# A change to a kernel

A Trainium2 kernel in raw Bass. Each change is traced through the code before it is run; then its result is given, and at the end why.

## The inputs

From the reference program:

~~~python
D_MODEL = 1024
BATCH = 1
SEQ = 512
DEPTH = 2
CONF_WIDTH = 512
CONF_KERNEL = 31
SC_WIDTH = 512
SC_KERNEL = 3
MLA_HEADS = 8
QK_NOPE = 64
QK_ROPE = 32
V_HEAD = 64
Q_LORA = 384
KV_LORA = 256
MLA_WIDTH = MLA_HEADS * V_HEAD
ROPE_THETA = 10000.0
Q_BLOCK = 128
N_BRANCH = 3
LN_EPS = 1e-5
RMS_EPS = 1e-6
DEEPNORM_ALPHA = (2 * DEPTH) ** 0.25
DEEPNORM_BETA = (8 * DEPTH) ** -0.25
ADA_SCALE = 0.5
IN_SIZES = (2 * CONF_WIDTH, CONF_WIDTH, 3 * SC_WIDTH, SC_WIDTH, Q_LORA, KV_LORA, QK_ROPE, MLA_WIDTH, N_BRANCH * D_MODEL)
D_IN = 2 * CONF_WIDTH + CONF_WIDTH + 3 * SC_WIDTH + SC_WIDTH + Q_LORA + KV_LORA + QK_ROPE + MLA_WIDTH + N_BRANCH * D_MODEL
CTX_LEN = 256
GRID_W = 64
N_MIXERS = 2
EXPAND = 2
D_INNER = EXPAND * D_MODEL
MLSTM_HEADS = 4
MLSTM_HEAD_DIM = D_INNER // MLSTM_HEADS
CHUNK = 64
CONV_K = 3
FOURIER_GROUPS = 8
FOURIER_GROUP_DIM = D_INNER // FOURIER_GROUPS
N_MLSTM_LAYERS = (DEPTH + 1) // 2
N_FOURIER_LAYERS = DEPTH // 2
EPS = 1e-6
H = MLSTM_HEADS
def setup_inputs(seed=0):
    out = dict(first_inputs(seed))
    for name, value in second_inputs(seed + 1).items():
        if name != "x":
            out[name + "_2"] = value
    return out
def setup_inputs(seed=0):
    import zlib
    import numpy as np
    out = dict(_drawn_inputs(seed))
    spreads = {}
    factors = {'b_ada': 8.0,
     'conv_a_w': 2.808,
     'conv_a_b': 8.0,
     'ln_a_g': 8.0,
     'ln_a_b': 8.0,
     'q_norm_g': 8.0,
     'kv_norm_g': 8.0,
     'w_uq': 8.0,
     'w_ukv': 4.372,
     'w_c_out': 4.558,
     'm_conv_b_2': 3.446,
     'm_b_i_2': 8.0}
    for name, (base, spread) in spreads.items():
        noise = np.random.default_rng([zlib.crc32(name.encode()), seed]).standard_normal(out[name].shape)
        drawn = base * np.exp(spread * noise) if base else spread * noise
        out[name] = __import__('jax').numpy.asarray(drawn.astype(out[name].dtype))
    for name, factor in factors.items():
        out[name] = (out[name] * factor).astype(out[name].dtype)
    return out
~~~

## The kernel

This version passes the check below. Parts that the changes do not touch are left out, as marked.

~~~python
from contextlib import ExitStack
import numpy as np
import concourse.bass as bass
from concourse import mybir
F32 = mybir.dt.float32
F32R = mybir.dt.float32r
I32 = mybir.dt.int32
ACT = mybir.ActivationFunctionType
ALU = mybir.AluOpType
AX = mybir.AxisListType.X
D = 1024
KT = D // 128
S = 512
# ... lines 14 to 31 left out
FG = 8
FD = E2 // FG
# ... lines 34 to 41 left out
ADA_PARTS = 3 * D // S
# ... lines 43 to 67 left out
class Count:
# ... lines 69 to 76 left out
    def also(self, *label):
        assert label not in self.at, label
        self.at[label] = self.n
    def when(self, *label):
        return self.known[label] if self.known is not None else 1
def program(nc, io, known):
    ctx = ExitStack()
    with ctx:
# ... lines 85 to 89 left out
        def sem(name):
            return ctx.enter_context(nc.semaphore(name))
        KB = 1024
# ... lines 93 to 131 left out
        ada = at(o_small + 384, [128, 5, 3 * KT])
# ... lines 133 to 142 left out
        banks = [ctx.enter_context(nc.psum_tensor(f"bank{i}", [128, 512], F32)) for i in range(8)]
        x_park = nc.dram_tensor("x_park", [KT, 128, S], F32, kind="Internal").ap()
        pe_done, act_done, dve_done = sem("pe_done"), sem("act_done"), sem("dve_done")
        weights_hi, weights_lo = sem("weights_hi"), sem("weights_lo")
# ... lines 147 to 155 left out
        ctx_x = at(100 * KB, [128, KT, CTX])
        ctx_tmp = [at((108 + i) * KB, [128, CTX]) for i in range(5)]
        kH, kL = at(124 * KB, [128, NC, SEQ], F32R), at(136 * KB, [128, NC, SEQ], F32R)
        qH, qL = at(148 * KB, [128, NC, S], F32R), at(156 * KB, [128, NC, S], F32R)
        qcH, qcL = at(164 * KB, [128, CTX], F32R), at(165 * KB, [128, CTX], F32R)
        xm_f = [at((166 + 3 * i) * KB, [128, SEQ]) for i in range(2)]
        xmH, xmL = at(172 * KB, [128, SEQ], F32R), at(175 * KB, [128, SEQ], F32R)
        grid_pad = at(178 * KB, [128, GR + 2, GW + 2])
        line_pad = at(178 * KB + 2688, [128, CTX + 2])
        c_acc = [at((182 + 3 * i) * KB, [128, SEQ]) for i in range(2)]
        gate_w = at(188 * KB, [128, 3 * NC, 128], F32R)
        c_sig = at(194 * KB, [128, SEQ])
        g_in, g_z, g_e, g_lf, g_one = (at(o * KB, [128, SEQ]) for o in (172, 175, 178, 188, 191))
        g_F = [at((100 + 3 * i) * KB, [128, SEQ]) for i in range(2)]
        g_M = [at((106 + 3 * i) * KB, [128, SEQ]) for i in range(2)]
        g_m = [at((112 + 3 * i) * KB, [128, SEQ]) for i in range(2)]
        g_Mb = at(96 * KB, [128, SEQ])
        xm_t = at(84 * KB, [128, NC, SEQ])
        y_a = at(84 * KB, [128, NC, S])
        vH, vL = at(96 * KB, [128, 6, DH], F32R), at(108 * KB, [128, 6, DH], F32R)
        s_t = at(120 * KB, [128, 4, SEQ])
        y_b = at(132 * KB, [128, NC, S])
        g_row = at(140 * KB, [128, 2, SEQ])
        w_dir = at(146 * KB, [128, 2, SEQ])
        p_sum = at(152 * KB, [128, SEQ])
        ptH, ptL = at(155 * KB, [128, SEQ], F32R), at(158 * KB, [128, SEQ], F32R)
        g_G = at(o_acc, [128, SEQ])
        s_f = at(o_acc, [128, SEQ])
        h_c = at(164 * KB, [128, 4, DH])
        yH, yL = at(172 * KB, [128, NC, S], F32R), at(180 * KB, [128, NC, S], F32R)
        t2 = [at((188 + 2 * i) * KB, [128, S]) for i in range(4)]
        mask_b = at(R_C, [128, 128])
        m_cols = at(R_C + 512, [128, 4, 4, 8])
        h_st, h_mv = at(R_C + 1024, [128, 6]), at(R_C + 1056, [128, 4, 2])
        h_sd, den = at(R_C + 1088, [128, 4]), at(R_C + 1120, [128, 4])
        fyH, fyL = at(84 * KB, [128, 16, S], F32R), at(116 * KB, [128, 16, S], F32R)
        d_raw = at(84 * KB, [128, 2 * 256 + 8 * HP])
        dft1H, dft1L = at(148 * KB, [128, 2, 256], F32R), at(150 * KB, [128, 2, 256], F32R)
        dft2H, dft2L = at(152 * KB, [128, 8, HP], F32R), at(152 * KB + 8256, [128, 8, HP], F32R)
        F0 = 152 * KB + 16512
        f_uH, f_uL = at(F0, [128, 2, S], F32R), at(F0 + 4 * KB, [128, 2, S], F32R)
        f_yH, f_yL = at(F0 + 8 * KB, [128, 4, 256], F32R), at(F0 + 12 * KB, [128, 4, 256], F32R)
        f_b = at(F0 + 16 * KB, [128, HP])
        f_t = at(F0 + 16 * KB + 1056, [128, 2, S])
        f_rstd = at(F0 + 16 * KB + 1056, [128, S])
        f_s = [at(F0 + 20 * KB + 1056 + 2 * KB * i, [128, S]) for i in range(2)]
        assert F0 + 24 * KB + 1056 <= R_C + T
        xm_park = nc.dram_tensor("xm_park", [MH, NC, 128, SEQ], F32, kind="Internal").ap()
        xc_park = nc.dram_tensor("xc_park", [MH, NC, 128, S], F32, kind="Internal").ap()
        s_park = nc.dram_tensor("s_park", [MH, 4, 128, SEQ], F32, kind="Internal").ap()
        ctx_landed, dft_landed, mask_landed = sem("ctx_landed"), sem("dft_landed"), sem("mask_landed")
        xm_parked, xc_parked = ([sem(f"{n}_parked{i}") for i in range(2)] for n in ("xm", "xc"))
        s_parked, xc_low = sem("s_parked"), sem("xc_low")
        xm_back, xc_back, s_back = sem("xm_back"), sem("xc_back"), sem("s_back")
        A_STORED = [("x", 0, 0), ("gates", 0), ("x", 0, 1), ("x", 0, 2), ("x", 0, 3)]
        for h in range(MH):
            A_STORED += [("x", h + 1, 0)] if h + 1 < MH else []
            A_STORED += [("q", h, 0), ("q", h, 1), ("k", h, 0), ("k", h, 1)]
            A_STORED += [("gates", h + 1)] + [("x", h + 1, c) for c in (1, 2, 3)] if h + 1 < MH else []
        A_ORDER = [("gates", 0), *(("x", 0, c) for c in range(NC))]
        for h in range(MH):
            more = h + 1 < MH
            queries, keys = [("q", h, 0), ("q", h, 1)], [("k", h, 0), ("k", h, 1)]
            ahead = [("x", h + 1, c) for c in ((1,) if h else (1, 2))] if more else []
            A_ORDER += [("x", h + 1, 0)] if more else []
            A_ORDER += ahead + queries + keys if h == 0 else queries + ahead + keys
            A_ORDER += ([("x", h + 1, 2), ("gates", h + 1), ("x", h + 1, 3)] if h else [("x", 1, 3), ("gates", 1)]) if more else []
        AB = {key: BASE_A + i for i, key in enumerate(A_ORDER)}
        A_SOURCE = [BASE_A + A_STORED.index(key) for key in A_ORDER]
        def B_Z(h): return BASE_B + PER_HEAD_B * h
        def B_W(h): return BASE_B + PER_HEAD_B * h + 8
        def B_FU(g): return BASE_F + (4 * g - 2 if g else 0)
        def B_FZ(g): return BASE_F + 4 * g + (4 if g + 1 < FG else 2)
        B_FO = BASE_F + 4 * FG
        F_BANK = (2, 3, 7)
        PAIR_A, PAIR_B, PAIR_C = (0, 2), (1, 3), (4, 5)
        QUERY_BANK = (PAIR_A, PAIR_B, PAIR_C, PAIR_A)
        KEY_BANK = (PAIR_B, PAIR_A)
        S_BANK = (PAIR_B, PAIR_A)
        def X_BANK(h, c): return (PAIR_A, PAIR_B, PAIR_C, PAIR_A)[c] if h == 0 else PAIR_B if (h, c) == (1, 1) else PAIR_C
# ... lines 236 to 241 stand in the diff
        P, A, Dn = cp.when, ca.when, cd.when
        def V(name, l=0, j=0, n=1):
            return vec[:, VEC[name, l] + j:VEC[name, l] + j + n]
        block = ctx.enter_context(nc.Block())
        def B_QL(l): return PER_LAYER * l
        def B_KVL(l): return PER_LAYER * l + 3
        def B_KR(l): return PER_LAYER * l + 5
        def B_UQ(l): return PER_LAYER * l + 6
        def B_UKV(l): return PER_LAYER * l + 9
        def B_A(l): return PER_LAYER * l + 11
        def B_B(l): return PER_LAYER * l + 19
        def B_AG(l): return PER_LAYER * l + 35
        def B_CG(l): return PER_LAYER * l + 39
        def B_Y(l): return PER_LAYER * l + 43
        def B_O(l): return PER_LAYER * l + 79
        UNITS = [(i, h) for i in range(4) for h in range(HEADS)]
        def units_of(step): return 0 if step == 0 else 1 if step < 23 else 2 if step < 28 else 0
        ADA_PAIR = [[(1, 0, 1), (3, 1, 4)], [(2, 1, 2), (2, 2, 3)]]
        ADA_STEPS = sorted([*range(12), *range(0, 12, 3)])
        ADA_LATE, ADA_FEW, ADA_DENSE = 39, 12, 49
        ADA_AT = ADA_STEPS + [ADA_LATE + m * (ADA_DENSE - ADA_LATE) // ADA_FEW for m in range(ADA_FEW)]
        ADA_AT += [ADA_DENSE + m * 27 // (16 * (ADA_PARTS - 1) - ADA_FEW) for m in range(16 * (ADA_PARTS - 1) - ADA_FEW)]
        ADA_COLUMNS = {15: 0, **{ADA_AT[16 * g + 15] + 3: g for g in range(1, ADA_PARTS)}}
        def ada_block(l, g, n):
            return g * 16 + n if l == 0 else 96 + g * 8 + n // 2
        UKV_BLOCKS = [B_UKV(l) + k for l in range(L1) for k in range(2)]
        def by_head(raw): return raw[:].rearrange("p (h t c) -> p h t c", h=HEADS, t=2)
        @block.sync
        def _(sp):
            def first_ada(k):
                sp.dma_start(ada_first[k][:], io["w_ada"][2 * k:2 * k + 2].rearrange("t p c -> p t c")).then_inc(ada_first_landed[k], 16)
            sp.dma_start(c_in[:], io["c_cols"]).then_inc(c_landed, 16)
            first_ada(1)
            first_ada(3)
            for r in range(RING):
                sp.dma_start(w_raw[r][:], io["blocks"][r]).then_inc(raw_landed[r], 16)
            sp.dma_start(vec[:], io["vectors"]).then_inc(vec_landed, 16)
            first_ada(9)
            first_ada(11)
            for j in range(KT // 2, KT):
                sp.dma_start(x[:, j, :], io["x"][j]).then_inc(x_landed[1], 16)
            for k in (4, 12, 5, 13, 6, 14, 7):
                first_ada(k)
            sp.wait_ge(dve_done, Dn("ada_first", 0))
            first_ada(15)
            sp.dma_start(ident[:], io["ident"]).then_inc(consts_landed, 16)
            sp.dma_start(mask[:], io["causal"]).then_inc(consts_landed, 16)
            for k in range(2):
                sp.dma_start(ada_raw[k][:], io["w_ada"][48 + k]).then_inc(ada_landed[k], 16)
            for k in range(16, 24):
                first_ada(k)
            def load_block(b, slot):
                sp.wait_ge(weights_lo, b + 1)
                sp.dma_start(w_raw[slot][:], io["blocks"][b + RING]).then_inc(raw_landed[slot], 16)
            def load_products(l, at):
                for m in range(16 * ADA_PARTS):
                    k = ada_block(l, *divmod(m, 16))
                    if ADA_AT[m] == at and (l == 0 or m % 2) and k + 2 < 144:
                        sp.wait_ge(ada_sums, 96 * l + m + 1)
                        sp.dma_start(ada_raw[k % 2][:], io["w_ada"][48 + k + 2]).then_inc(ada_landed[k % 2], 16)
            for l in range(L1):
                first, last = PER_LAYER * l, PER_LAYER * (l + 1)
                for b in range(first, first + 12):
                    load_block(b, b % RING)
                    load_products(l, b - first)
                with sp.Fori((first + 12) // RING, (first + ADA_LATE) // RING) as i:
                    for r in range(RING):
                        load_block(i * RING + r, r)
                for b in range(first + ADA_LATE, min(last, BASE_A - RING)):
                    load_block(b, b % RING)
                    load_products(l, b - first)
            for n, source in enumerate(A_SOURCE):
                b = BASE_A - RING + n
                sp.wait_ge(weights_lo, b + 1)
                sp.dma_start(w_raw[b % RING][:], io["blocks"][source]).then_inc(raw_landed[b % RING], 16)
            with sp.Fori(BASE_B // RING - 1, NBLOCKS // RING - 1) as i:
                for r in range(RING):
                    load_block(i * RING + r, r)
        @block.gpsimd
        def _(pool):
            def low_part(b, slot):
# ... lines 323 to 326 left out
                low.then_inc(weights_lo, 1)
            def key_value_low(b):
# ... lines 329 to 334 left out
                low.then_inc(weights_lo, 1)
# ... lines 336 to 360 left out
        @block.scalar
        def _(act):
            split = [0]
            def split_to(n):
                while split[0] < min(n, NBLOCKS):
# ... lines 366 to 369 left out
                    elif b >= RING:
                        act.wait_ge(pe_done, P("block", b - RING))
# ... lines 372 to 399 left out
            def u_high(l, j):
                act.wait_ge(dve_done, Dn(l, "u", j))
                if l and j == 0:
                    act.wait_ge(pe_done, P("block", B_Y(l - 1) + 35))
# ... lines 404 to 423 left out
            for l in range(L1):
# ... lines 425 to 636 left out
                for j in range(KT):
# ... lines 638 to 643 left out
                    if l < L1 - 1:
                        continue
# ... lines 646 to 653 left out
                    if j in (5, 6):
                        for i in CONTEXT_PART[j]:
                            norm_high(cH2, i, CTX, ada[:, 3, i:i + 1], ("nc",), ctx_tmp)
# ... lines 657 to 663 left out
                if l == L1 - 1:
                    for i in CONTEXT_PART[7]:
                        norm_high(cH2, i, CTX, ada[:, 3, i:i + 1], ("nc",), ctx_tmp)
# ... lines 667 to 677 left out
            for j in range(KT):
                norm_high(uH, j, S, ada[:, 2, j:j + 1], ("n0",))
# ... lines 680 to 745 left out
            for h in range(MH):
# ... lines 747 to 791 left out
                if more:
# ... lines 793 to 809 left out
                    continue
# ... lines 811 to 821 left out
            for h in range(MH):
# ... lines 823 to 830 left out
                def weights_dir(i):
# ... lines 832 to 841 left out
                    ca.also("w_dir", h, i)
# ... lines 843 to 910 left out
            for j in range(KT):
                norm_high(uH, j, S, ada[:, 4, j:j + 1], ("n1",))
# ... lines 913 to 925 left out
            def fz_evac(g):
# ... lines 927 to 930 left out
                for c in range(2):
                    act.wait_ge(pe_done, P("fz", g, c))
                    if g:
                        act.wait_ge(dve_done, Dn("f_yL", g - 1, c))
                    act.activation(f_s[c][:], banks[c][:], ACT.Tanh, scale=0.5).then_inc(act_done, a("fz", g, c))
                    split_to(B_FZ(g) + c + 1 + RING)
            def fy_high(g):
                for c in range(2):
                    act.wait_ge(dve_done, Dn("fy", g, c))
                    act.activation(fyH[:, 2 * g + c, :], f_s[c][:], ACT.Copy, scale=0.5).then_inc(act_done, a("fyH", g, c))
            fu_evac(0)
            fy_evac(0)
            for g in range(FG):
                if g + 1 < FG:
                    fu_evac(g + 1)
                fz_evac(g)
                if g + 1 < FG:
                    fy_evac(g + 1)
                fy_high(g)
            for j in range(KT):
                act.wait_ge(pe_done, P("f_out", j))
# ... lines 952 to 959 left out
        @block.vector
        def _(dve):
# ... lines 962 to 981 left out
            def first_ada_part(part, tiles=KT):
# ... lines 983 to 994 left out
                cd.also("ada_first", part)
            def ada_out(row, bias, first, n, at=0):
                dve.tensor_tensor(ada[:, row, first:first + n], banks[7][:, at + first:at + first + n],
                                  V("b_ada", bias, first, n), ALU.add).then_inc(dve_done, d())
            made = [0]
            def products(block):
                l, at = divmod(block, PER_LAYER)
# ... lines 1002 to 1044 left out
            def first_half(half):
# ... lines 1046 to 1048 left out
                cd.also("first_out", half)
                wd()
                dve.tensor_scalar(scale1[:, 0, 4 * half:4 * half + 4], ada[:, 0, KT + 4 * half:KT + 4 * half + 4], 1.0, None, ALU.add)\
# ... lines 1052 to 1058 left out
            def norm_scales(row, g):
                wd()
                dve.tensor_scalar(scale1[:, 0, :], ada[:, row, KT:2 * KT], 1.0, None, ALU.add).then_inc(dve_done, d())
# ... lines 1062 to 1084 left out
            def context_parts(js):
                norm_parts(ctx_x, cH2, cL2, js, CTX, lambda i: ada[:, 3, i:i + 1], ("nc",), ctx_tmp)
            def gate_over_alpha(l):
                gate = ada[:, l, 2 * KT:3 * KT]
                wd()
                dve.tensor_scalar(gate, gate, 1.0 / ALPHA, None, ALU.mult).then_inc(dve_done, d())
            def input_scales(l):
                wd()
                dve.tensor_scalar(scale1[:, 1, :], ada[:, l, KT:2 * KT], 1.0, None, ALU.add).then_inc(dve_done, d())
# ... lines 1094 to 1098 left out
                dve.tensor_tensor(scale1[:, 1, :], scale1[:, 1, :], ada[:, l, 0:KT], ALU.add).then_inc(dve_done, d(l, "input_scales"))
# ... lines 1100 to 1104 left out
            def spread_gates(h):
                b = AB["gates", h]
                dve.wait_ge(weights_lo, b + 1)
# ... lines 1108 to 1115 left out
                cd.also("gate_w", h)
            for l in range(L1):
                for j in range(KT + 2 if l == 0 else 0):
# ... lines 1119 to 1125 left out
                    if j < KT:
                        if j >= 3:
                            wd(l, "uL", j - 3)
                        dve.tensor_scalar(tmp[U_TMP[j % 3]][:], x[:, j, :], scale1[:, 0, j:j + 1], ada[:, l, j:j + 1],
# ... lines 1130 to 1165 left out
                if l == 0:
# ... lines 1167 to 1169 left out
                    cd.also("first_gate")
# ... lines 1171 to 1271 left out
                for j in range(NA):
# ... lines 1273 to 1296 left out
                    def mid(j=j):
# ... lines 1298 to 1301 left out
                        cd.also(l, "bsilu", j)
# ... lines 1303 to 1313 left out
                for j in range(NA):
# ... lines 1315 to 1321 left out
                    cd.also(l, "csilu", j)
# ... lines 1323 to 1343 left out
                for j in range(KT):
# ... lines 1345 to 1348 left out
                    if j % 2 == 0:
                        continue
# ... lines 1351 to 1367 left out
                cd.also("ada_out", l)
# ... lines 1369 to 1372 left out
                for j in range(KT):
# ... lines 1374 to 1377 left out
                    dve.scalar_tensor_tensor(x[:, j, :], banks[j % 2][:], ada[:, l, 2 * KT + j:2 * KT + j + 1], held[:, j, :], ALU.mult, ALU.add)\
# ... lines 1379 to 1405 left out
            norm_parts(x, uH, uL, range(KT), S, lambda j: ada[:, 2, j:j + 1], ("n0",), ready=lambda j: (L1 - 1, "y", j))
# ... lines 1407 to 1409 left out
            def conv(h, c, first=0, last=12):
# ... lines 1411 to 1430 left out
                if last == len(order):
                    cd.also("conv", h, c)
# ... lines 1433 to 1520 left out
            def diag(h, i):
# ... lines 1522 to 1526 left out
                cd.also("w_diag", h, i)
            def weigh(h, i):
# ... lines 1529 to 1555 left out
                cd.also("p_sum", h, i)
            for h in range(MH):
# ... lines 1558 to 1598 left out
                weigh(h, 0)
                values((4, 5))
                diag(h, 1)
                gate_head(0)
                turned(0)
                weigh(h, 1)
                wd()
                diag(h, 2)
                centre(0)
                turned(1)
                weigh(h, 2)
                wd()
                diag(h, 3)
                gate_head(1)
                centre(1)
                turned(2)
                weigh(h, 3)
                centre(2)
                turned(3)
                gate_head(2)
                centre(3)
                wa("h_std", h)
                dve.reciprocal(h_sd[:], h_sd[:]).then_inc(dve_done, d())
                wd()
                for i in range(4):
                    dve.tensor_scalar(h_c[:, i, :], h_c[:, i, :], h_sd[:, i:i + 1], None, ALU.mult).then_inc(dve_done, d("h_n", h, i))
                head_out(0)
                head_out(1)
                gate_head(3)
                head_out(2)
                head_out(3)
                for j in range(KT):
                    if h == MH - 1 and j == 6:
                        wa("dftH")
                        low(dft1L[:].rearrange("p k c -> p (k c)"), d_raw[:, 0:512], dft1H[:].rearrange("p k c -> p (k c)"))
                        low(dft2L[:].rearrange("p k c -> p (k c)"), d_raw[:, 512:], dft2H[:].rearrange("p k c -> p (k c)"), "dftL")
                    wp("out", h, j)
                    dve.scalar_tensor_tensor(x[:, j, :], banks[W_BANK[j % 4]][:], ada[:, 2, 2 * KT + j:2 * KT + j + 1], x[:, j, :],
                                             ALU.mult, ALU.add).then_inc(dve_done, d("x2", h, j))
                wd()
            norm_scales(4, 1)
            norm_recip(S, ("n1",))
            norm_parts(x, uH, uL, range(KT), S, lambda j: ada[:, 4, j:j + 1], ("n1",))
            def fu_parts(g):
                for c in range(2):
                    wa("f_uH", g, c)
                    low(f_uL[:, c, :], banks[c][:], f_uH[:, c, :], "f_uL", g, c)
            def fy_parts(g):
                for t in range(4):
                    wa("f_yH", g, t)
                    low(f_yL[:, t, :], banks[F_BANK[t % 3]][:, 0:256], f_yH[:, t, :], "f_yYL", g, t)
            def fz_parts(g):
                wa("f_b", g)
                n = HP - 1
                wd()
                dve.tensor_tensor(f_t[:, 0, 0:n], banks[4][:, 0:n], f_b[:, 0:n], ALU.subtract).then_inc(dve_done, d())
                dve.tensor_tensor(f_t[:, 1, 0:n], banks[4][:, 0:n], f_b[:, 0:n], ALU.add).then_inc(dve_done, d())
                wd()
                for k in range(2):
                    dve.tensor_copy(f_t[:, k, n:S], f_t[:, 1 - k, 1:n - 1][:, ::-1]).then_inc(dve_done, d())
                wd()
                dve.tensor_copy(f_t[0:1, 1, 0:n], banks[6][0:1, 0:n]).then_inc(dve_done, d())
                dve.tensor_copy(f_t[0:1, 1, n:S], banks[6][0:1, 1:n - 1][:, ::-1]).then_inc(dve_done, d("f_sym", g))
                for c in range(2):
                    wa("fz", g, c)
                    twice_sigmoid_times(f_s[c][:], f_s[c][:], banks[c][:], "fz", g, c)
                    wd()
                    dve.tensor_tensor(f_s[c][:], f_s[c][:], f_t[:, c, :], ALU.mult).then_inc(dve_done, d("fy", g, c))
            def fy_low(g):
                for c in range(2):
                    wa("fyH", g, c)
                    low_of(0.5, fyL[:, 2 * g + c, :], f_s[c][:], fyH[:, 2 * g + c, :], "f_yL", g, c)
            fu_parts(0)
            fy_parts(0)
            for g in range(FG):
                if g + 1 < FG:
                    fu_parts(g + 1)
                fz_parts(g)
                if g + 1 < FG:
                    fy_parts(g + 1)
# ... lines 1679 to 1685 stand in the diff
            wd()
            for j in range(KT):
                dve.scalar_tensor_tensor(x[:, j, :], x[:, j, :], V("norm_f", 0, j), f_rstd[:], ALU.mult, ALU.mult)\
                    .then_inc(dve_done, d("out", j))
        @block.tensor
        def _(pe):
            def product(out, wh, wl, xh, xl, start, stop):
                pe.matmul(out, wh, xh, start=start, stop=False)
                pe.matmul(out, wh, xl, start=False, stop=False)
                return pe.matmul(out, wl, xh, start=False, stop=stop)
            def w_at(b, s):
                h, lo = w_hi[b % RING], w_lo[b % RING]
                return h[:, s * 128:(s + 1) * 128], lo[:, s * 128:(s + 1) * 128]
            def chunk(out, tiles, label, ends=()):
                for n, (b, s, xh, xl) in enumerate(tiles):
                    if n == 0 or b != tiles[n - 1][0]:
                        pe.wait_ge(weights_lo, b + 1)
                    wh, wl = w_at(b, s)
                    mm = product(out, wh, wl, xh, xl, n == 0, n == len(tiles) - 1)
                    if b in ends and n + 1 < len(tiles) and tiles[n + 1][0] != b:
                        mm.then_inc(pe_done, p("block", b))
                mm.then_inc(pe_done, p(*label))
                if tiles[-1][0] in ends:
                    cp.also("block", tiles[-1][0])
                for b in ends:
                    pair_columns(b)
            def u_chunk(bank, b, label):
                chunk(bank[:], [(b, k, uH[:, k, :], uL[:, k, :]) for k in range(KT)], label, (b,))
            def first_chunks(out, b, labels, ready, xh=uH, xl=uL, middle=None):
                for k in range(KT):
                    if k == KT // 2 and middle:
                        middle()
                    pe.wait_ge(dve_done, ready(k))
                    for n, bank in enumerate(out):
                        if k == 0:
                            pe.wait_ge(weights_lo, b + n + 1)
                        wh, wl = w_at(b + n, k)
                        mm = product(bank[:], wh, wl, xh[:, k, :], xl[:, k, :], k == 0, k == KT - 1)
                        if k == KT - 1:
                            mm.then_inc(pe_done, p(*labels[n]))
                            cp.also("block", b + n)
            def ada_columns(part, sums, taken):
                for which, acc in enumerate(sums):
                    for j in range(4):
                        o = 24 * which + 4 * part + j
                        mm = pe.matmul(banks[7][:, o:o + 1], acc[:, 128 * j:128 * (j + 1)], ones[:, 0:1], start=True, stop=True)
                mm.then_inc(taken, 1)
            def gate_columns(part):
                pe.wait_ge(dve_done, Dn("first_out", 1))
                pe.wait_ge(dve_done, Dn("ada_first", part))
                ada_columns(part, [tmp[4]], gate_taken)
            def pair_columns(b):
                l, n = divmod(b, PER_LAYER)
                if l < L1 and n in ADA_COLUMNS:
                    g = ADA_PARTS * l + ADA_COLUMNS[n]
                    pe.wait_ge(ada_sums, 16 * (g + 1))
                    if n == 15:
                        pe.wait_ge(dve_done, Dn("ada_out", 0) if l else Dn("first_gate"))
                    ada_columns(g % ADA_PARTS, ada_acc[g % 2], ada_taken)
            def sum_rows(bank, tile, n, j, label):
                pe.matmul(bank[:], ones[:], tile, start=(j == 0), stop=(j == n - 1)).then_inc(pe_done, p(*label))
            def context_tile(c):
                b = AB["x", 0, c]
                pe.wait_ge(dve_done, Dn("nc", "uL", KT - 1))
                pe.wait_ge(weights_lo, b + 1)
                for k in range(KT):
                    product(banks[2 + c][:, 0:CTX], *w_at(b, k), cH2[:, k, :], cL2[:, k, :], k == 0, k == KT - 1)
            def norm_sums(js, cols, label, tmp=tmp, bank=3):
                for j in js:
                    pe.wait_ge(act_done, A(*label, "sq", j))
                    tile = sq_t[j % 3] if tmp is sq_t else tmp[j % 2]
                    pe.matmul(banks[bank][:, 0:cols], ones[:], tile[:, 0:cols], start=(j == 0), stop=(j == KT - 1))\
                        .then_inc(pe_done, p(*label, "sq", j))
            def first_scale(half):
                part, k0 = 2 + half, half * KT // 2
                if half:
                    pe.wait_ge(act_done, A("ada_row", 0))
                for k in range(k0, KT):
                    if k % 2 == 0:
                        pe.wait_ge(ada_first_landed[4 * part + k // 2], 16)
# ... lines 1766 to 1783 left out
            for l in range(L1):
# ... lines 1785 to 1807 left out
                for h in range(HEADS):
# ... lines 1809 to 1817 left out
                    chunk(banks[Q_BANK[h % 4]][:], tiles, (l, "q", h), ends)
                pe.wait_ge(dve_done, Dn(l, "knL", 1))
                b = B_UKV(l)
                for n in range(HEADS // 2):
# ... lines 1822 to 1825 left out
                    chunk(banks[KV_BANK[n % 2]][:], [(b + k, n, knH[:, k, :], knL[:, k, :]) for k in range(2)], (l, "k", n))
                for t in range(4):
                    pe.wait_ge(act_done, A(l, "v", t - 2) if t >= 2 else A(l, "k", 5 + 2 * t))
                    for k in range(2):
                        vh, vl = (w[(b + k) % RING][:, HEADS * NOPE:] for w in (w_hi, w_lo))
                        xh, xl = knH[:, k, t * 128:(t + 1) * 128], knL[:, k, t * 128:(t + 1) * 128]
                        mm = product(banks[KV_BANK[t % 2]][:], xh, xl, vh, vl, k == 0, k == 1)
                    mm.then_inc(pe_done, p(l, "v", t))
                cp.also("block", b)
                cp.also("block", b + 1)
# ... lines 1836 to 1946 left out
                cp.also(l, "a_mean")
# ... lines 1948 to 1954 left out
                for q in range(4):
# ... lines 1956 to 1959 left out
                    for c in range(2):
                        jj = 2 * q + c
                        for k in range(3):
# ... lines 1963 to 1973 left out
                            chunk(banks[2 + n % 5][:], [(b, 4 * half + i, xh[:, i, :], xl[:, i, :]) for i in range(NA)],
# ... lines 1975 to 1977 left out
                for j in range(2, KT):
                    pe.wait_ge(dve_done, Dn(l, "r", j - 2))
                    chunk(banks[j % 2][:], [(B_O(l) + j, k, mH[:, k, :], mL[:, k, :]) for k in range(KT)], (l, "wo", j), (B_O(l) + j,))
# ... lines 1981 to 1989 left out
            def pair(b, slots, lat, con, bank_pair, label, free, end):
# ... lines 1991 to 1993 left out
                pe.wait_ge(weights_lo, b + 1)
                for n, s in enumerate(slots):
                    wh, wl = w_at(b, s)
                    first, last = n == 0, n == len(slots) - 1
                    product(banks[latents][:], wh, wl, *lat(n), first, last)
                    mm = product(banks[context][:, 0:CTX], wh, wl, *con(n), first, last)
                mm.then_inc(pe_done, p(*label))
                if end:
                    cp.also("block", b)
# ... lines 2003 to 2028 left out
            def gate_x(h, c):
# ... lines 2030 to 2033 left out
                if c == 0 and h:
                    cp.also("block", AB["gates", h])
# ... lines 2036 to 2049 left out
            for k in range(KT):
                pe.wait_ge(dve_done, Dn("n0", "uL", k))
                for c in range(2):
                    mm = product(banks[c][:], *w_at(AB["x", 0, c], k), uH[:, k, :], uL[:, k, :], k == 0, k == KT - 1)
                    if k == KT - 1:
                        mm.then_inc(pe_done, p("xm", 0, c))
                        cp.also("block", AB["x", 0, c])
# ... lines 2057 to 2059 left out
            for h in range(MH):
# ... lines 2061 to 2069 left out
                for k in range(NC):
                    pe.wait_ge(xc_low, NC * h + k + 1)
                    for e in range(3 if h else 2):
                        if k == 0:
                            pe.wait_ge(weights_lo, b + e // 2 + 1)
# ... lines 2075 to 2081 left out
                        w = w_at(b + e // 2, 4 * (e % 2) + k)
                        product(banks[latents][:], *w, xcH[:, k, CTX:], xcL[:, k, CTX:], k == 0, k == NC - 1)
                        mm = product(banks[context][:, 0:CTX], *w, xcH[:, k, 0:CTX], xcL[:, k, 0:CTX], k == 0, k == NC - 1)
                        if k == NC - 1:
                            mm.then_inc(pe_done, p("q", h, e))
                            if e == 1:
                                cp.also("block", b)
# ... lines 2089 to 2105 left out
                for i in range(4):
# ... lines 2107 to 2109 left out
                    for k in range(NC):
                        qh, ql = qH[:, k, 128 * i:128 * (i + 1)], qL[:, k, 128 * i:128 * (i + 1)]
                        product(banks[latents][:], qh, ql, kH[:, k, CTX:], kL[:, k, CTX:], k == 0, k == NC - 1)
                        mm = product(banks[context][:, 0:CTX], qh, ql, kH[:, k, 0:CTX], kL[:, k, 0:CTX], k == 0, k == NC - 1)
# ... lines 2114 to 2135 left out
            for h in range(MH):
# ... lines 2137 to 2154 left out
                def weighted_values(i):
                    pe.wait_ge(dve_done, Dn("ptL", h, i))
                    pe.wait_ge(dve_done, Dn("h_c", h, i - 2) if i >= 2 else Dn("vL", h, 5))
                    for t in range(6):
                        mm = product(banks[4 + i % 2][:], ptH[:, 128 * t:128 * (t + 1)], ptL[:, 128 * t:128 * (t + 1)],
# ... lines 2160 to 2174 left out
                values(range(4))
                if h:
                    o_chunk(h, 0)
                    values((4, 5))
                z_chunk(h, 0)
                if h == 0:
                    values((4, 5))
                turn(0)
                o_chunk(h, 1)
                weighted_values(0)
                turn(1)
                z_chunk(h, 1)
                weighted_values(1)
                turn(2)
                o_chunk(h, 2)
                weighted_values(2)
                turn(3)
                z_chunk(h, 2)
                weighted_values(3)
                o_chunk(h, 3)
                turn_back(0)
                turn_back(1)
                z_chunk(h, 3)
                turn_back(2)
                turn_back(3)
                for c in range(NC):
                    pe.wait_ge(dve_done, Dn("yL", h, c))
                    for j in range(4):
                        b = B_W(h) + j // 2
                        if c == 0:
                            if j < 2:
                                pe.wait_ge(*((dve_done, Dn("z_gate", h, 3)) if j else (act_done, A("o", h, 3))))
                            pe.wait_ge(weights_lo, b + 1)
                        wh, wl = w_at(b, 4 * (j % 2) + c)
                        mm = product(banks[W_BANK[j]][:], wh, wl, yH[:, c, :], yL[:, c, :], c == 0, c == NC - 1)
                        if c == NC - 1:
                            mm.then_inc(pe_done, p("out", h, j))
                            if j % 2:
                                cp.also("block", b)
                for j in range(4, KT):
                    pe.wait_ge(dve_done, Dn("x2", h, j - 4))
                    b = B_W(h) + j // 2
                    chunk(banks[W_BANK[j % 4]][:], [(b, 4 * (j % 2) + c, yH[:, c, :], yL[:, c, :]) for c in range(NC)], ("out", h, j),
                          (b,) if j % 2 else ())
            norm_sums(range(KT), S, ("n1",), sq_t)
            def fu(g):
                for c in range(2):
                    pe.wait_ge(dve_done, Dn("fz", g - 2, c) if g >= 2 else Dn("f_uL", 0, c))
                    u_chunk(banks[c], B_FU(g) + c, ("fu", g, c))
            def st1(g):
                pe.wait_ge(dve_done, Dn("f_uL", g, 1))
                for t in range(4):
                    if g or t >= 3:
                        pe.wait_ge(dve_done, Dn("f_yYL", g, 0) if t == 3 else Dn("f_yYL", g - 1, 3 if t == 0 else t))
                    for k in range(2):
                        mm = product(banks[F_BANK[t % 3]][:, 0:256], f_uH[:, k, 128 * t:128 * (t + 1)], f_uL[:, k, 128 * t:128 * (t + 1)],
                                     dft1H[:, k, :], dft1L[:, k, :], k == 0, k == 1)
                    mm.then_inc(pe_done, p("st1", g, t))
            def st2(g):
                pe.wait_ge(dve_done, Dn("f_yYL", g, 3))
                if g:
                    pe.wait_ge(dve_done, Dn("f_sym", g - 1))
                for bank, part, table in ((4, 0, 0), (5, 1, 4), (6, 1, 0)):
                    for t in range(4):
                        mm = product(banks[bank][:, 0:HP], f_yH[:, t, 128 * part:128 * (part + 1)], f_yL[:, t, 128 * part:128 * (part + 1)],
                                     dft2H[:, table + t, :], dft2L[:, table + t, :], t == 0, t == 3)
                mm.then_inc(pe_done, p("st2", g))
            def fz(g):
                for c in range(2):
                    pe.wait_ge(dve_done, Dn("f_uL", min(g + 1, FG - 1), c))
                    if g + 1 == FG:
                        pe.wait_ge(dve_done, Dn("fz", g - 1, c))
                    u_chunk(banks[c], B_FZ(g) + c, ("fz", g, c))
            first_chunks(banks[0:2], B_FU(0), [("fu", 0, c) for c in range(2)], lambda k: Dn("n1", "uL", k))
            pe.wait_ge(dve_done, Dn("dftL"))
            st1(0)
            for g in range(FG):
                if g + 1 < FG:
                    fu(g + 1)
                st2(g)
# ... lines 2255 to 2266 stand in the diff
    return np.ascontiguousarray(np.asarray(v).reshape(-1, 128).T)
def tiles_of(w):
    k, n = w.shape
    return w.reshape(k // 128, 128, n // 128, 128).transpose(2, 0, 1, 3)
def block_of(tiles):
    b = np.zeros((128, BLK), np.float32)
    for i, t in enumerate(tiles):
        b[:, i * 128:(i + 1) * 128] = t
    return b
def layer_blocks(g, l):
    w = g["w_in"][l]
    sizes = (2 * WA, WA, 3 * WA, WA, QL, KVL, ROPE, WA, 3 * D)
    off = np.concatenate([[0], np.cumsum(sizes)])
    part = {n: w[:, off[i]:off[i + 1]] for i, n in enumerate(("a", "ag", "b", "bg", "q", "kv", "kr", "cg", "mg"))}
    swap = np.r_[ROPE // 2:ROPE, 0:ROPE // 2]
    out = [block_of(t) for t in tiles_of(part["q"])] + [block_of(t) for t in tiles_of(part["kv"])]
    kr = np.zeros((D, 128), np.float32)
    kr[:, 64:96], kr[:, 96:128] = part["kr"], part["kr"][:, swap]
    out += [block_of(t) for t in tiles_of(kr)]
    uq = g["w_uq"][l].reshape(QL, HEADS, NOPE + ROPE)
    uq = np.concatenate([uq, uq[:, :, NOPE:][:, :, swap]], axis=2).reshape(QL, HEADS * 128)
    t = tiles_of(uq).reshape(-1, 128, 128)
    out += [block_of(t[8 * i:8 * i + 8]) for i in range(3)]
    out += [g["w_ukv"][l][:128], g["w_ukv"][l][128:]]
    a = tiles_of(part["a"])
    for j in range(NA):
        out += [block_of(a[NA + j]), block_of(a[j])]
    b, bg = tiles_of(part["b"]), tiles_of(part["bg"])
    for j in range(NA):
        out += [block_of(b[j]), block_of(b[2 * NA + j]), block_of(b[NA + j]), block_of(bg[j])]
    out += [block_of(t) for t in tiles_of(part["ag"])] + [block_of(t) for t in tiles_of(part["cg"])]
    mg = tiles_of(part["mg"])
    ya, yb, yc = (tiles_of(g[n][l]) for n in ("w_a_out", "w_b_out", "w_c_out"))
    for q in range(4):
        for j in (2 * q, 2 * q + 1):
            out += [block_of(mg[k * KT + j]) for k in range(3)]
        y = [t for j in (2 * q, 2 * q + 1) for m in (ya, yb, yc) for t in m[j]]
        out += [block_of(y[8 * i:8 * i + 8]) for i in range(3)]
    out += [block_of(t) for t in tiles_of(g["w_o"][l])]
    assert len(out) == PER_LAYER
    return out
def vectors_of(g):
    v = np.zeros((128, NVEC), np.float32)
    def put(name, l, cols):
        v[:cols.shape[0], VEC[name, l]:VEC[name, l] + cols.shape[1]] = cols
    def taps(w):
        k = w.shape[0]
        return w.reshape(k, -1, 128).transpose(2, 1, 0).reshape(128, -1)
    for l in range(L1):
        put("conv_a_w", l, taps(g["conv_a_w"][l]))
        put("conv_b_w", l, taps(g["conv_b_w"][l]))
        for n in ("conv_a_b", "ln_a_g", "ln_a_b", "q_norm_g", "kv_norm_g", "ln_g", "ln_b"):
            put(n, l, columns(g[n][l]))
        put("b_ada", l, columns(g["b_ada"][l]))
        put("b_ada", 2 + l, columns(g["b_ada_2"][l]))
    put("norm_g", 0, columns(g["norm_g_2"]))
    put("m_conv_w", 0, taps(g["m_conv_w_2"][0].reshape(9, E2)))
    put("m_conv_b", 0, columns(g["m_conv_b_2"][0]))
    put("m_ln_w", 0, columns(g["m_ln_w_2"][0]))
    put("m_skip", 0, columns(g["m_skip_2"][0]))
    put("norm_f", 0, columns(g["norm_f_2"]))
    put("m_b_i", 0, g["m_b_i_2"][0].reshape(2 * MH, 1))
    v[32:32 + 2 * MH, VEC["m_b_f", 0]] = g["m_b_f_2"][0].reshape(2 * MH)
    v[1:, VEC["not_first", 0]] = 1.0
    inv = (THETA ** (-np.arange(0, ROPE, 2, dtype=np.float32) / ROPE)).astype(np.float32)
    rope = np.zeros((128, 4), np.float32)
    rope[64:, 0] = np.tile(inv, 4)
    rope[64:96, 1], rope[64:96, 2] = 0.25, np.pi / 2
    rope[64:, 3] = 1.0
    rope[96:112, 3] = -1.0
    put("rope", 0, rope)
    return v
def second_blocks(g):
    w = g["m_w_in_2"][0]
    xm, o, z = (tiles_of(w[:, i * E2:(i + 1) * E2]) for i in range(3))
    wif = g["m_w_if_2"][0].reshape(2, 3, MH, NC, 128, 2, MH)
    def gates(h):
        t = wif[:, :, h].transpose(3, 1, 2, 4, 0, 5).reshape(128, 3 * NC * 16)
        b = np.zeros((128, BLK), np.float32)
        b[:, :t.shape[1]] = t
# ... lines 2347 to 2364 left out
    order = np.concatenate([np.r_[0:128, 128, 255:128:-1] + FD * q for q in range(FG)])
# ... lines 2366 to 2368 left out
    for q in range(FG):
        seq += [u[2 * q + 2], u[2 * q + 3]] if q + 1 < FG else []
# ... lines 2371 to 2391 left out
def layout(inputs):
# ... lines 2393 to 2396 left out
    ada = [w.reshape(KT, 128, ADA_PARTS, S).transpose(2, 0, 1, 3) for w in (*g["w_ada"], *g["w_ada_2"])]
    ada = np.concatenate([a.reshape(-1, 128, S) for a in (ada[0], np.stack([ada[1], ada[3]], axis=1), ada[2])])
    cs = np.stack([g["c"][0], g["c_2"][0], g["c_ctx_2"], g["c"][0]], axis=-1)
    out = {
# ... lines 2401 to 2405 left out
        "w_ada": ada,
# ... lines 2407 to 2424 left out
~~~

## The check

Each version is built for the chip and then run in the instruction-level simulator with its race detector on. The run must end, and the outputs must be finite and agree with the reference within bounds. A version can fail by a data race, a semaphore race, a deadlock, NaN or inf, wrong values, a read of memory that it has not written, or a refusal by the build. The simulator fills memory that was never written with NaN and refuses most reads of bytes that still belong to an earlier tile. The race detector takes semaphore waits and drains, with what follows from them, as order. Queue order serves between TensorE's matmuls and transposes, except in the row-tile case below; on another engine it does not order a compute instruction's write after an earlier compute instruction's read, whatever the distance. It also counts as data races, when nothing orders them, two engines on one PSUM bank and 32-partition quadrant, reads included; two matmuls from different row tiles of one tiling mode into one bank and quadrant; and two Pool instructions in which different Q7 cores both read or both write the same 16 partitions, the cores being counted from each operand's start partition. A wait on an engine's compute instruction covers its earlier compute instructions. Most reads of SBUF or PSUM bytes last written under another tensor's name are refused, padding included.

## Change 1, to the kernel above

~~~diff
--- before.py
+++ after.py
@@ -236,6 +236,7 @@
         V_BANK = (6, 7, 2, 3, 6, 7)
         W_BANK = (0, 1, 6, 7)
         GQ, GK, GV = 0, NC, 2 * NC
+        OUT_BANK = (7, 2)
         CONTEXT_PART = {5: range(4), 6: range(4, 6), 7: range(6, KT)}
         cp, ca, cd = (Count(known and known[i]) for i in range(3))
         p, a, d = cp.mark, ca.mark, cd.mark
@@ -1679,7 +1680,7 @@
                 fy_low(g)
             for j in range(KT):
                 wp("f_out", j)
-                dve.scalar_tensor_tensor(x[:, j, :], banks[j % 2][:], ada[:, 4, 2 * KT + j:2 * KT + j + 1], x[:, j, :],
+                dve.scalar_tensor_tensor(x[:, j, :], banks[OUT_BANK[j % 2]][:], ada[:, 4, 2 * KT + j:2 * KT + j + 1], x[:, j, :],
                                          ALU.mult, ALU.add).then_inc(dve_done, d("x3", j))
             wa("nf", "std")
             dve.reciprocal(f_rstd[:], f_rstd[:]).then_inc(dve_done, d())
@@ -2255,12 +2256,24 @@
                 fz(g)
                 if g + 1 < FG:
                     st1(g + 1)
-            pe.wait_ge(dve_done, Dn("f_yL", FG - 1, 1))
+            pe.wait_ge(dve_done, Dn("f_yL", FG - 2, 1))
             for j in range(KT):
                 if j >= 2:
                     pe.wait_ge(dve_done, Dn("x3", j - 2))
                 b = B_FO + 2 * j
-                chunk(banks[j % 2][:], [(b + k // 8, k % 8, fyH[:, k, :], fyL[:, k, :]) for k in range(16)], ("f_out", j), (b, b + 1))
+                if j:
+                    chunk(banks[OUT_BANK[j % 2]][:], [(b + k // 8, k % 8, fyH[:, k, :], fyL[:, k, :]) for k in range(16)], ("f_out", j), (b, b + 1))
+                    continue
+                for k in range(16):
+                    if k % 8 == 0:
+                        pe.wait_ge(weights_lo, b + k // 8 + 1)
+                    if k >= 14:
+                        pe.wait_ge(dve_done, Dn("f_yL", FG - 1, k - 14))
+                    mm = product(banks[OUT_BANK[0]][:], *w_at(b + k // 8, k % 8), fyH[:, k, :], fyL[:, k, :], k == 0, k == 15)
+                    if k == 7:
+                        mm.then_inc(pe_done, p("block", b))
+                mm.then_inc(pe_done, p("f_out", 0))
+                cp.also("block", b + 1)
             norm_sums(range(KT), S, ("nf",), f_s)
     return cp.at, ca.at, cd.at
 def columns(v):
~~~

### Trace

1. The diff, in order.
 - Constants: adds `OUT_BANK = (7, 2)`.
 - Vector: the `x3` update reads `banks[OUT_BANK[j % 2]]` instead of `banks[j % 2]`.
 - Tensor: the wait before the output loop drops from `Dn("f_yL", FG - 1, 1)` to `Dn("f_yL", FG - 2, 1)`.
 - Tensor: j ≥ 1 still uses `chunk`, now into banks 2 and 7.
 - Tensor: j = 0 is written by hand over 16 k, with waits on `weights_lo` and `f_yL`, and marks `("block", b)`, `("f_out", 0)` and `("block", b + 1)`.

2. Bank pairing. The PE writes j=0 to bank 7, j=1 to bank 2, j=2 to 7, and so on to j=7 in bank 2. The DVE reads `OUT_BANK[j % 2]` after `wp("f_out", j)`, so each j uses the same bank on both sides. For j=2 the PE waits `Dn("x3", 0)`, the last reader of bank 7; for j=7 it waits `Dn("x3", 5)`, the last reader of bank 2. The reuse distance is intact.

3. Who used banks 7 and 2 just before? `F_BANK = (2, 3, 7)` and `F_BANK[t % 3]` give st1 t=0 in bank 2, t=1 in bank 3, t=2 in bank 7, t=3 in bank 2. The last st1 is st1(7), issued at the end of trip g=6. Its readers are ACT in `fy_evac(7)` and the DVE in `fy_parts(7)`. Is f_out 0 able to start under a late reader? The PE goes st1(7), then in trip g=7 `st2(7)`, whose first line is `pe.wait_ge(dve_done, Dn("f_yYL", g, 3))`. That is the DVE's last read of these banks, and a wait covers the earlier t=0..2. Each `low(... "f_yYL", g, t)` follows `wa("f_yH", g, t)`, so the ACT evacuations are covered through the DVE. f_out 0 comes after st2(7) and fz(7) on the PE. Banks 7 and 2 are free in every quadrant.

4. Other engines on 7 and 2 while the early f_out 0 runs. At that time the DVE may be in `fz_parts(7)`: it reads `banks[4]`, `banks[6]`, `banks[0]` and `banks[1]`. ACT reads `banks[c]` for the Tanh, plus whatever produces `f_b`; those lines are left out. st2 writes banks 4, 5, 6, and the DVE takes 4 and 6, so bank 5 is the natural source of `f_b`; bank 7 holds nothing of st2. The old banks 0 and 1 are still being read by fz(7), which the new banks avoid. `norm_sums(..., ("nf",), f_s)` uses its default bank 3, neither of the two.

5. Rows of `fyH` and `fyL`. Group g writes rows 2g and 2g+1. The first wait is `f_yL(6, 1)`, which covers rows 0 to 13 of fyL. Each fyL follows `wa("fyH", g, c)`, so fyH rows 0 to 13 are covered too. In the loop k=0..13 reads only those. k=14 waits `Dn("f_yL", 7, 0)` and reads row 14. k=15 waits `Dn("f_yL", 7, 1)` and reads row 15. No row is read before its write. The labels `f_yL` (from `fy_low`) and `f_yYL` (from `fy_parts`) are distinct, and the code uses `f_yL`.
 For j ≥ 1 the PE is already past the k=15 wait, so `chunk` over all 16 rows has order.

6. Weights. b = `B_FO`. At k=0 the wait is `weights_lo >= b + 1`, at k=8 `b + 2`; `chunk` waits `b' + 1` on each change of block, so the values agree. `w_at(b + k // 8, k % 8)` matches the tile tuples. `product` receives out, two weights, two data, start `k == 0`, stop `k == 15`, as in `chunk`. Only the very first matmul starts the group, and no other matmul writes bank 7 meanwhile.

7. Marks. `chunk` with ends `(b, b + 1)` would increment with `("block", b)` after k=7, then with `("f_out", j)`, then `also` the second block. The hand loop does the same two increments in the same order. Neither label is repeated, since j=0 `continue`s out of nothing else: `chunk` runs only under `if j:`. `pair_columns(b)` is skipped, but it acts only for `l < L1`, and `B_FO` lies beyond `BASE_B` and both layers, so it would do nothing. All increments of `pe_done` are from the PE in matmul order, so no new semaphore race arises.

8. Is block b released too soon? `("block", b)` sits on the k=7 product's last matmul, the last to read w slot `b % RING`. The later eight read the next slot. The Trainium skill page "TensorE: Matmul & The Clock Gate" says matmuls complete in program order, so earlier reads of the slot are done at that increment. Its release now may precede `f_yL(7, ·)`, but no later matmul reads block b from the slot.

9. Can the mid-group wait deadlock? The PE at k=14 needs the DVE's `fy_low(7)`, which needs ACT's `fy_high(7)`, which follows `fz_evac(7)`. That evacuation needs P("fz", 7, c), already issued, and `split_to(B_FZ(7) + c + 1 + RING)`. `B_FZ(7) = BASE_F + 30`, so c=1 splits blocks below `BASE_F + 32 + RING`, i.e. `B_FO + RING`. The latest needs `P("block", B_FZ(7) + 1)`, carried by fz(7, 1). No step waits on f_out. Blocks B_FO and B_FO + 1 are split within that same range, so k=0 and k=8 get their weights as well. The DVE reaches `wp("f_out", 0)` only after `fy_low(7)`. No cycle.

10. The tail. ACT's `P("f_out", j)` loop has its body left out. f_out 0 still completes only after `f_yL(7, 1)`, so whatever ACT does to `f_s` afterwards still follows the DVE's last `low_of` reads of `f_s`. The DVE's x3 update has one PSUM input and SBUF scalar and tensor, legal and unchanged in shape; `OUT_BANK` tiles are [128, 512] fp32, exactly one bank.

11. Weighing. No fault stands in the printed lines. The riskiest new access is f_out 0 writing bank 7 while the tail of group 7 is still in flight; `pe.wait_ge(dve_done, Dn("f_yYL", g, 3))` in `st2(7)` closes it, and the k ≥ 14 waits close the last two rows. The remaining doubt is in the omitted ACT lines. The forecast is a pass.

Verdict before the run: it passes the check (chance of passing: 93 in 100).

### Result

The version passed the check. It also gave the right result on a Trainium2 chip.

## Why change 1 passed

A near version failed with a data race:

~~~text
PsumBankConflict: PSUM bank conflict (core 0): PE WRITE(bank0) and the earlier Activation READ(bank0) both use PSUM bank 0, partitions 0-31, and nothing orders them: the earlier instruction is Activation instruction #1405 and engine PE is only synchronized with Activation instructions through #1403.
Prior Instruction I-4795 : ACT Activation wait:S[dve_done]>=2070 out=[dt.float32@t177_193696_225_set:[[512, 128], [1, 512]]] in=[dt.float32@bank0_set:[[512, 128], [1, 512]], 0, 0.5, 0] func=ActivationFunctionType.Tanh  update:S[act_done]++1
[cut]
~~~

From that version to this one:

~~~diff
--- before.py
+++ after.py
@@ -237,4 +237,5 @@
         W_BANK = (0, 1, 6, 7)
         GQ, GK, GV = 0, NC, 2 * NC
+        OUT_BANK = (7, 2)
         CONTEXT_PART = {5: range(4), 6: range(4, 6), 7: range(6, KT)}
         cp, ca, cd = (Count(known and known[i]) for i in range(3))
@@ -1680,5 +1681,5 @@
             for j in range(KT):
                 wp("f_out", j)
-                dve.scalar_tensor_tensor(x[:, j, :], banks[j % 2][:], ada[:, 4, 2 * KT + j:2 * KT + j + 1], x[:, j, :],
+                dve.scalar_tensor_tensor(x[:, j, :], banks[OUT_BANK[j % 2]][:], ada[:, 4, 2 * KT + j:2 * KT + j + 1], x[:, j, :],
                                          ALU.mult, ALU.add).then_inc(dve_done, d("x3", j))
             wa("nf", "std")
@@ -2262,5 +2263,5 @@
                 b = B_FO + 2 * j
                 if j:
-                    chunk(banks[j % 2][:], [(b + k // 8, k % 8, fyH[:, k, :], fyL[:, k, :]) for k in range(16)], ("f_out", j), (b, b + 1))
+                    chunk(banks[OUT_BANK[j % 2]][:], [(b + k // 8, k % 8, fyH[:, k, :], fyL[:, k, :]) for k in range(16)], ("f_out", j), (b, b + 1))
                     continue
                 for k in range(16):
@@ -2269,5 +2270,5 @@
                     if k >= 14:
                         pe.wait_ge(dve_done, Dn("f_yL", FG - 1, k - 14))
-                    mm = product(banks[0][:], *w_at(b + k // 8, k % 8), fyH[:, k, :], fyL[:, k, :], k == 0, k == 15)
+                    mm = product(banks[OUT_BANK[0]][:], *w_at(b + k // 8, k % 8), fyH[:, k, :], fyL[:, k, :], k == 0, k == 15)
                     if k == 7:
                         mm.then_inc(pe_done, p("block", b))
~~~

Output chunk 0 can now start before group 7's gate is finished: the early wait is only `Dn("f_yL", FG - 2, 1)`, and the two last waits come at k = 14 and 15. During k = 0 to 13, Activation and Vector may still read `banks[0]` and `banks[1]`, written by `fz(7)`. `OUT_BANK = (7, 2)` keeps the early matmuls off them.

Banks 7 and 2 last held `st1(7)`. Before `f_out` 0, the PE passes `st2(7)`, which opens with `pe.wait_ge(dve_done, Dn("f_yYL", g, 3))`. That Vector work follows `wa("f_yH", g, t)`, so both readers of those banks are done.

The near version wrote chunk 0 into `banks[0]`. Its message names a PE write and an Activation Tanh read of bank0, with PE synchronized only through Activation #1403 while the read is #1405. The printed match is `act.activation(f_s[c][:], banks[c][:], ACT.Tanh, scale=0.5)`, likely g = 7, c = 0. The message does not identify the PE write, likely the first product of chunk 0.

The rule, from the message and the check, is that two engines on one bank and quadrant need an order. The PSUM page makes the same collision a hardware error. The near version on a chip: not run.

The trace in hindsight. The forecast was right. Steps 3 and 4 decided it: banks 7 and 2 are free after `st2(7)`, while banks 0 and 1 are still in use. Steps 5 and 7 recount correctly: rows 0 to 13 are covered by `f_yL(6, 1)`, rows 14 and 15 by their own waits, and the two `pe_done` increments keep their order.

Step 4 is loosely worded: banks 0 and 1 are "still being read by fz(7)", but `fz(7)` writes them; `fz_evac(7)` and `fz_parts(7)` read them. Step 7 misplaces the `continue`: it stands under `if j:`, so j ≥ 1 executes it and j = 0 falls through to the hand loop; its conclusion that no label is repeated holds.

Step 4 guessed that bank 5 feeds `f_b`, and steps 9 and 10 rested on Activation lines left out. The pass settles for this version that these hide no failure the check detects; the chip also gave the right result.

To carry over. When a PE chunk is moved ahead of the wait that drained the previous stage, check for its destination bank that some wait the PE still passes covers the last Activation and Vector reads of it, separately from the waits on its operands.
